# A change to a kernel

A Trainium2 kernel in raw Bass. Each change is traced through the code before it is run; then its result is given, and at the end why.

## The inputs

From the reference program:

~~~python
D_MODEL = 1024
BATCH = 1
SEQ = 512
DEPTH = 1
CONV_CH = D_MODEL
CONV_WIDTH = 31
N_HEADS = 16
HEAD_DIM = 64
ATTN_DIM = N_HEADS * HEAD_DIM
DILATION_GROUPS = ((128, 1), (512, 4), (2048, 16))
ATTN_BLOCK = 128
D_FF = 2816
FFN_CONV_WIDTH = 3
EPS = 1e-6
SPLITS = (2 * CONV_CH, 2 * CONV_CH + ATTN_DIM, 2 * CONV_CH + 2 * ATTN_DIM, 2 * CONV_CH + 3 * ATTN_DIM)
IN_COLS = 2 * CONV_CH + 3 * ATTN_DIM + 2 * D_MODEL
DEPTH_2 = 2
CHUNK = 64
Q_BLOCK = 128
N_MIXERS = 3
HEAD_DIM_2 = D_MODEL // N_HEADS
INNER = N_HEADS * HEAD_DIM_2
IDX_HEADS = 8
IDX_DIM = 64
TOPK_MAX = 256
DIFF_HEADS = N_HEADS // 2
DIFF_DIM = HEAD_DIM_2
ROPE_THETA = 10000.0
LN_EPS = 1e-5
RMS_EPS = 1e-5
ALPHA = (2.0 * DEPTH_2) ** 0.25
BETA = (8.0 * DEPTH_2) ** -0.25
A_IN = 4 * INNER + IDX_HEADS * IDX_DIM + IDX_HEADS + IDX_DIM
B_IN = 4 * INNER
C_IN = 4 * INNER
_drawn_inputs = setup_inputs
def setup_inputs(seed=0):
    out = dict(first_inputs(seed))
    for name, value in second_inputs(seed + 1).items():
        if name != "x":
            out[name + "_2"] = value
    return out
def setup_inputs(seed=0):
    import zlib
    import numpy as np
    out = dict(_drawn_inputs(seed))
    spreads = {}
    factors = {'gate_b': 8.0, 'conv_b': 3.847, 'q_norm_g': 3.914, 'k_norm_g': 3.407, 'ffn_conv_b': 3.867}
    for name, (base, spread) in spreads.items():
        noise = np.random.default_rng([zlib.crc32(name.encode()), seed]).standard_normal(out[name].shape)
        drawn = base * np.exp(spread * noise) if base else spread * noise
        out[name] = __import__('jax').numpy.asarray(drawn.astype(out[name].dtype))
    for name, factor in factors.items():
        out[name] = (out[name] * factor).astype(out[name].dtype)
    return out
~~~

## The kernel

This version passes the check below. Parts that the changes do not touch are left out, as marked.

~~~python
from contextlib import ExitStack
import concourse.bass as bass
import numpy as np
from concourse import mybir
F32 = mybir.dt.float32
F32R = mybir.dt.float32r
ALU = mybir.AluOpType
ACT = mybir.ActivationFunctionType
AX = mybir.AxisListType
P = 128
SEQ = 512
TT = SEQ // P
D = 1024
KT = D // P
HEADS = 16
HD = 64
PAIRS = HEADS // 2
CW = 31
# ... lines 19 to 23 left out
CHUNK = 64
EPS = 1e-6
LN_EPS = 1e-5
ALPHA = 4.0 ** 0.25
SLAB = KT * P
SLOTS = 4
BIG = 1e30
MARK = -3e38
# ... lines 32 to 37 stand in the diff
    ("qk_b", 2), ("v_b", 8), ("stick", 3 * PAIRS - 2), ("out_b", 8),
]
SLAB0, _n = {}, 0
for _name, _count in PHASES:
    SLAB0[_name] = _n
    _n += _count
SLABS = _n
SLAB_END = {name: SLAB0[name] + count for name, count in PHASES}
TILES = [
    ("glu", 16), ("qkv", 20), ("early", 4), ("v_tail", 4), ("conv_out", 8), ("gates", 12), ("attn_out", 8), ("w_out", 8),
    ("up", 2 * FT), ("down", 8), ("idx", 6), ("q2", 8), ("x_idx", 5), ("kv2", 16), ("g2", 8), ("out_a", 8),
    ("qk_b", 2), ("v_b", 8), ("stick", 3 * PAIRS - 2), ("out_b", 8),
]
TILE0, _n = {}, 8
for _name, _count in TILES:
    TILE0[_name] = _n
# ... lines 54 to 67 left out
def quarters(fill, first):
    at, out = 4 * first, {}
    for i, row in enumerate(fill):
# ... lines 71 to 74 left out
A_QUARTERS, A_SLABS = quarters(A_FILL, 0)
B_QUARTERS, B_SLABS = quarters(B_FILL, B_EARLY)
A_GATES = [(0, 0), (1, 4), (0, 1), (0, 2), (1, 5), (0, 3), (0, 4), (1, 6), (0, 5), (0, 6), (1, 7), (0, 7)]
assert A_SLABS == 16 - A_EARLY == len(A_GATES) and B_SLABS == 8
def slabs_done(table, i, q):
    return [n for n, part in table[i, q] if part == 3]
PROB_AT = [0, P, 3 * P, 6 * P]
PT_BLOCKS = 13
# ... lines 83 to 90 stand in the diff
              cos=TT * 32, sin=TT * 32)
SMALL = dict(ln_g=KT, ln_b=KT, g1=KT, gate_b=2 * KT, conv_b=KT, conv_g=KT, qg=1, kg=1, g2=KT, conv_w=KT * CW,
             fw=2 * FT * FCW, fb=2 * FT)
def columns(widths):
    at, out = 0, {}
    for name, w in widths.items():
        out[name] = slice(at, at + w)
        at += w
    return out, at
C_AT, C_W = columns(CONSTS)
S_AT, S_W = columns(SMALL)
def program(nc, x, wstream, consts, small, lnv, out):
    with ExitStack() as ctx:
        def fixed(name, shape, dt=F32):
            return ctx.enter_context(nc.sbuf_tensor(name, shape, dt))
        sems = {}
        def sem(name):
            if name not in sems:
                sems[name] = ctx.enter_context(nc.semaphore(name))
            return sems[name]
        PSUM = ctx.enter_context(nc.psum_tensor("PSUM", [P, 8, SEQ], F32))
        W_HI = fixed("W_HI", [P, SLOTS, SLAB], F32R)
# ... lines 113 to 131 stand in the diff
        with nc.sbuf_tensor("O_HI", [P, TT, D], F32R) as O_HI:
            with nc.sbuf_tensor("O_LO", [P, TT, D], F32R) as O_LO:
                pass
        QKV = tmp("QKV", [P, 3, TT, D])
        with nc.sbuf_tensor("HEAD_BIAS", [P, 2, SEQ], F32) as HEAD_BIAS:
            pass
        with nc.sbuf_tensor("TRIANGLE", [P, 3, P], F32R) as TRIANGLE:
            with nc.sbuf_tensor("REST_EVEN", [P, 2, 3 * P], F32) as REST_EVEN:
                pass
        MASK = tmp("MASK", [P, MB_W])
        conv = scope.enter_context(ExitStack())
# ... lines 143 to 149 stand in the diff
        QK_SQ = conv.enter_context(nc.sbuf_tensor("QK_SQ", [P, 2, D], F32))
        CONV_HI = conv.enter_context(nc.sbuf_tensor("CONV_HI", [P, KT, SEQ], F32R))
        CONV_SQ = CONV_IN[:, :, 0:SEQ]
        conv.close()
        att = scope.enter_context(ExitStack())
        def attention_buffer(name, shape, dt=F32):
            return att.enter_context(nc.sbuf_tensor(name, shape, dt))
# ... lines 157 to 166 left out
        att.close()
        ix = scope.enter_context(ExitStack())
        def index_buffer(name, shape, dt=F32):
            return ix.enter_context(nc.sbuf_tensor(name, shape, dt))
# ... lines 171 to 181 left out
        ix.close()
        stick = scope.enter_context(ExitStack())
        def stick_buffer(name, shape, dt=F32):
            return stick.enter_context(nc.sbuf_tensor(name, shape, dt))
        STICK_QK_HI = stick_buffer("STICK_QK_HI", [P, 2, 2, SEQ], F32R)
        STICK_QK_LO = stick_buffer("STICK_QK_LO", [P, 2, 2, SEQ], F32R)
        STICK_V = stick_buffer("STICK_V", [P, TT, 2, P], F32R)
        STICK_V_PARTS = STICK_V[:, :, :, :].rearrange("p t h (a d) -> p t (h a) d", d=HD)
        STICK_V_HI, STICK_V_LO = STICK_V_PARTS[:, :, 0:4:3, :], STICK_V_PARTS[:, :, 1:3, :]
        LOW_PRODUCTS = stick_buffer("LOW_PRODUCTS", [P, SEQ])
        TAKEN = stick_buffer("TAKEN", [P, 2, 10 * P])
        REST_ODD = stick_buffer("REST_ODD", [P, 2, SEQ])
        with nc.sbuf_tensor("NORM_GAINS", [P, 2, D], F32) as NORM_GAINS:
            pass
        WT_HI = stick_buffer("WT_HI", [P, 2, PT_BLOCKS, P], F32R)
        WT_LO = stick_buffer("WT_LO", [P, 2, PT_BLOCKS, P], F32R)
        norm_stats = stick_buffer("norm_stats", [P, TT, 2, 6])
        mean_var = stick_buffer("mean_var", [P, TT, 2])
        stick.close()
        scope.close()
# ... lines 202 to 209 stand in the diff
        def rest(q):
            return REST_ODD if q % 2 else REST_EVEN
        def wt_block(wt, q):
            return wt[:, 0:2, q:4 * q + 1:3, :]
        def wt_turned(q):
            n = (q + 1) * P
            if q < 2:
# ... lines 217 to 222 left out
        def o_part(k):
            return slice(k * P, (k + 1) * P)
# ... lines 225 to 228 left out
        tile_free = sem("tile_free")
        def cst(name):
            return CONST[:, C_AT[name]]
        def sml(name):
            return SMALLS[:, S_AT[name]]
        ident = cst("ident")
        st_q, st_k = qscale[:, 0:1], sml("kg")
# ... lines 236 to 243 left out
        def after(eng, name, count):
            if count > 0:
                eng.wait_ge(sem(name), count)
# ... lines 247 to 249 left out
        block = ctx.enter_context(nc.Block())
        @block.sync
        def _(sp):
            for t in range(TT):
                sp.dma_start(X_TOKENS[:, t, :], x[t * P:(t + 1) * P, :]).then_inc(x_in[t], 16)
            sp.dma_start(CONST[:, :], consts).then_inc(const_in, 16)
            sp.dma_start(SMALLS[:, :], small).then_inc(const_in, 16)
            sp.wait_ge(tile_free, TILE0["attn_out"] + 8)
            sp.dma_start(RESIDUAL, x.rearrange("(t p) d -> p t d", p=P)).then_inc(sem("res_in"), 16)
            for t in range(TT):
                parts = 2 if t == TT - 1 else 1
                for n in range(parts):
                    c = slice(n * D // parts, (n + 1) * D // parts)
                    sp.wait_ge(sem("normed"), TT + t + n + 1)
                    sp.dma_start(out[t * P:(t + 1) * P, c], RESIDUAL[:, t, c]).then_inc(sem("stored"), 16)
            sp.wait_ge(sem("stored"), 16 * (TT + 1))
        @block.gpsimd
        def _(pool):
            def remainder(n):
# ... lines 269 to 271 left out
                else:
                    pool.wait_ge(w_hi_in[r], 16 * (n // SLOTS + 1))
                    pool.tensor_scalar(W_LO[:, r, :], W_HI[:, r, :].bitcast(F32), -1.0, 0.0, ALU.mult, ALU.add)\
                        .then_inc(w_neg, 1)
                    pool.wait_ge(w_neg, n + 1 if n < ACT_NEGATED.start else n + 1 - len(ACT_NEGATED))
                pool.dma_start(W_LO[:, r, :], wstream[n], accum_op=ALU.add).then_inc(w_lo_in[r], 16)
            pool.memset(zero[:, :], 0.0).then_inc(sem("filled"), 1)
# ... lines 279 to 286 left out
        def _(pe):
# ... lines 288 to 293 left out
            def transpose_x(name, src, ready):
                for t in range(TT):
                    pe.wait_ge(*ready(t))
# ... lines 297 to 300 left out
            def turn_scaled(scaled, free):
                for c in range(2):
                    if c:
                        pe.wait_ge(tile_free, free)
                    for t in range(TT):
                        if c == 0:
                            pe.wait_ge(sem("x_scaled"), scaled + t + 1)
                        for k in range(4 * c, 4 * c + 4):
                            mm = pe.transpose(PSUM[:, k, t * P:(t + 1) * P], X_TOKENS[:, t, k * P:(k + 1) * P], ident)
# ... lines 310 to 313 left out
            def f_phase(name, ready, hi=lambda k: X_HI[:, k, :], lo=lambda k: X_LO[:, k, :], upper=0, wide=False):
                s0, t0 = SLAB0[name], TILE0[name]
                def turn(i, first):
                    for j in range(4):
# ... lines 318 to 320 left out
                        if wide:
                            pe.wait_ge(tile_free, t0 + max(0, 4 * i + j - 7))
                        else:
                            pe.wait_ge(tile_free, t0 - upper if first else t0 + 4 * i + j - 3)
# ... lines 325 to 334 left out
            def t_half(bank, s0, kts, hi, lo, free, ready=None, tokens=None, aside=None, slabs=None):
                pe.wait_ge(tile_free, free)
                banks = bank if isinstance(bank, tuple) else range(bank, bank + TT)
                def products(n, t):
                    s = (s0 + n) % SLOTS
                    for kk in range(2):
                        k = 2 * n + kk
                        if ready and t == 0:
                            ready(k)
                        a, w = slice(t * P, (t + 1) * P), slice(kk * SEQ, (kk + 1) * SEQ)
                        lh, ll = (hi[:, t, o_part(k)], lo[:, t, o_part(k)]) if hi is O_HI else (hi[:, k, a], lo[:, k, a])
                        mm = mm3(PSUM[:, banks[t], :], lh, ll, W_HI[:, s, w], W_LO[:, s, w], k == 0, k == kts - 1)
                    return mm
                def slab(n):
                    s = (s0 + n) % SLOTS
                    slab_ready(s0 + n)
                    for kk in range(2):
                        k = 2 * n + kk
                        if ready:
                            ready(k)
                        for t in range(TT):
                            a, w = slice(t * P, (t + 1) * P), slice(kk * SEQ, (kk + 1) * SEQ)
                            lh, ll = (hi[:, t, o_part(k)], lo[:, t, o_part(k)]) if hi is O_HI else (hi[:, k, a], lo[:, k, a])
                            mm = mm3(PSUM[:, banks[t], :], lh, ll, W_HI[:, s, w], W_LO[:, s, w], k == 0, k == kts - 1)
                    mm.then_inc(slab_done, 1)
                for n in slabs or range(kts // 2 - (2 if tokens else 0)):
                    if aside and n == aside[0]:
                        aside[1]()
                    slab(n)
                if tokens:
                    for t in range(TT):
                        for n in (kts // 2 - 2, kts // 2 - 1):
                            if t == 0:
                                slab_ready(s0 + n)
                            mm = products(n, t)
                            if t == TT - 1:
                                mm.then_inc(slab_done, 1)
                        if t < TT - 1:
                            mm.then_inc(sem(tokens), 1)
            def t_phase(name, ready=None, kts=KT, hi=X_HI, lo=X_LO, first_bank=0, ahead=0, tokens=None, aside=None):
                s0, t0, n = SLAB0[name], TILE0[name], kts // 2
                t_half(first_bank, s0, kts, hi, lo, t0 - ahead, ready)
                t_half(4 - first_bank, s0 + n, kts, hi, lo, t0, tokens=tokens, aside=aside)
            def t_loop(name, turns):
                s0, t0 = SLAB0[name], TILE0[name]
                pe.wait_ge(tile_free, t0)
# ... lines 381 to 383 left out
            def slab_quarter(n, part, s0, bank, free):
                s = (s0 + n) % SLOTS
                if part == 0:
                    slab_ready(s0 + n)
                    pe.wait_ge(tile_free, free)
                for k in range(2 * part, 2 * part + 2):
                    w = slice(k * P, (k + 1) * P)
                    mm = mm3(PSUM[:, bank, :], W_HI[:, s, w], W_LO[:, s, w], X_HI[:, k, :], X_LO[:, k, :],
                             k == 0, k == KT - 1)
                if part == 3:
                    mm.then_inc(slab_done, 1)
            def softmax_attention(a, name, table, early):
                s0, t0 = SLAB0[name], TILE0[name]
                def fill(i, q):
                    for n, part in table[i, q]:
                        slab_quarter(n, part, s0, SLAB_BANK, t0 + (n - 1 if early and n == early else n))
# ... lines 400 to 407 left out
                def scores(i, q):
                    par, n, c = i % 2, (q + 1) * P, slice(q * P, (q + 1) * P)
                    if q == 0:
                        after(pe, f"{a}_qk_lo", 2 * i + 2)
                    after(pe, f"{a}_biased", 2 * (4 * i + q) - 2)
                    for part in range(3):
                        l, r = (QK_LO if part == 2 else QK_HI), (QK_LO if part == 1 else QK_HI)
                        for h in range(2):
                            d = slice(h * HD, (h + 1) * HD)
                            mm = pe.matmul(PSUM[:, SCORE_BANK[q % 2][h], 0:n], l[d, par, 0, c], r[d, par, 1, 0:n],
                                           start=part == 0, stop=part == 2)
                    mm.then_inc(sem(f"{a}_scores"), 1)
                def turn_p(i, q):
                    after(pe, f"{a}_exp", 8 * i + 2 * q + 2)
                    for h in range(2):
# ... lines 423 to 433 left out
                        for kb in range(q + 1):
                            k = PROB_AT[q] + kb * P
                            mm = pe.transpose(PSUM[:, bank, at + kb * P:at + (kb + 1) * P], PROBS[:, h, k:k + P], ident)
                        if q > 1 or h == 1:
                            mm.then_inc(sem(f"{a}_pturned"), 1)
                def turn_inverse(i):
                    after(pe, f"{a}_spread", i + 1)
                    after(pe, f"{a}_o", i)
                    if early:
                        pe.wait_ge(tile_free, t0 + early)
# ... lines 444 to 446 left out
                def values(i):
# ... lines 448 to 450 left out
                    for h in range(2):
                        for kb in range(TT):
                            r = slice(4 * kb, 3 * kb + 4)
                            mm = mm3(PSUM[:, OUT_BANK, kb * P:], V_HI[:, kb, h, :], V_LO[:, kb, h, :],
                                     PT_HI[:, h, r, :].rearrange("p b q -> p (b q)"),
                                     PT_LO[:, h, r, :].rearrange("p b q -> p (b q)"),
                                     h == 0 and kb == 0, h == 1 and kb == TT - 1)
                    mm.then_inc(sem(f"{a}_pv"), 1)
                for n in range(early):
                    for part in range(4):
                        slab_quarter(n, part, s0, (SLAB_BANK, OUT_BANK)[n], t0)
# ... lines 462 to 466 left out
                for i in range(PAIRS):
                    scores(i, 0)
                    if i:
                        turn_p(i - 1, 2)
                    fill(i, 0)
                    scores(i, 1)
# ... lines 473 to 475 left out
                    fill(i, 1)
                    scores(i, 2)
                    fill(i, 2)
# ... lines 479 to 482 left out
                    scores(i, 3)
                    turn_p(i, 0)
                    turn_p(i, 1)
                    fill(i, 3)
                turn_p(PAIRS - 1, 2)
                fill(PAIRS, 0)
                turn_p(PAIRS - 1, 3)
                turn_inverse(PAIRS - 1)
                fill(PAIRS, 1)
# ... lines 492 to 500 stand in the diff
                        after(pe, "c_qk_lo", 2 * i + 2)
                    after(pe, "c_taken", 4 * i + q)
                    for part in range(3):
                        l, r = (STICK_QK_LO if part == 2 else STICK_QK_HI), (STICK_QK_LO if part == 1 else STICK_QK_HI)
                        for h in range(2):
                            d = slice(h * HD, (h + 1) * HD)
                            pe.matmul(PSUM[:, STICK_SCORE_BANK[h], 0:n], l[d, par, 0, c], r[d, par, 1, 0:n],
                                      start=part == 0, stop=False, skip_group_check=True)
                    for half in range(2):
                        for h in range(2):
                            d, at = slice(h * HD, (h + 1) * HD), q * P + half * HD
                            mm = pe.matmul(PSUM[:, STICK_SCORE_BANK[h], at:at + HD], TRIANGLE[d, 1 + half, :], TRIANGLE[d, 0, d],
                                           start=False, stop=half == 1, skip_group_check=True)
                    mm.then_inc(sem("c_scores"), 1)
                def turn_w(i, q):
                    after(pe, "c_weights", 4 * i + q + 1)
                    after(pe, "c_wt_lo", 4 * i + (0, 0, 2, 3)[q])
                    for h in range(2):
                        bank, at = (TURN_BANK[q], h * (q + 1) * P) if q < 2 else (TURN_BANK[h], 0)
                        for kb in range(q + 1):
                            k = PROB_AT[q] + kb * P
                            mm = pe.transpose(PSUM[:, bank, at + kb * P:at + (kb + 1) * P], TAKEN[:, h, k:k + P], ident)
                    mm.then_inc(sem("c_wturned"), 1)
# ... lines 524 to 544 stand in the diff
                    if i:
                        turn_w(i - 1, 3)
                    fill(i, 1)
                    scores(i, 2)
                    fill(i, 2)
                    if i:
                        values(i - 1)
                    turn_w(i, 0)
                    turn_w(i, 1)
                    scores(i, 3)
                    fill(i, 3)
                turn_w(PAIRS - 1, 2)
                s0, t0 = SLAB0["out_b"], TILE0["out_b"]
# ... lines 558 to 568 stand in the diff
            f_phase("glu", x_ready("n1"))
            t_loop("qkv", 2)
            t_half(0, SLAB0["qkv"] + 16, KT, X_HI, X_LO, TILE0["qkv"] + 12)
            for n in range(A_EARLY):
                for part in range(4):
                    slab_quarter(n, part, SLAB0["early"], 4 + n, TILE0["early"] - 4)
            pe.wait_ge(tile_free, TILE0["early"])
            pe.wait_ge(sem("conv_sum"), KT - 1)
            pe.matmul(PSUM[:, 0, :], cst("ones"), CONV_SQ[:, 0, :], start=True, stop=True).then_inc(sem("conv_ms"), 1)
            t_half(4, SLAB0["v_tail"], KT, X_HI, X_LO, TILE0["v_tail"])
            f_phase("conv_out", lambda k: pe.wait_ge(sem("conv_lo"), k + 1), lambda k: CONV_HI[:, k, :],
                    lambda k: CONV_LO[:, k, :], upper=4)
            pe.wait_ge(tile_free, TILE0["gates"])
            softmax_attention("a", "gates", A_QUARTERS, 0)
            f_phase("attn_out", lambda k: pe.wait_ge(sem("a_ol"), k + 1), lambda k: O_HI[:, :, o_part(k)],
                    lambda k: O_LO[:, :, o_part(k)], wide=True)
            t_phase("w_out", x_ready("mix"), ahead=4, tokens="w_out_token")
            turn_scaled(TT, TILE0["up"])
            f_phase("up", x_ready("n2"))
            def turn_residual(ks, bank, ready):
                pe.wait_ge(tile_free, ready)
                for t in range(TT):
                    for k in ks:
                        mm = pe.transpose(PSUM[:, bank + k - ks[0], t * P:(t + 1) * P], RESIDUAL[:, t, k * P:(k + 1) * P], ident)
                        if t == TT - 1:
                            mm.then_inc(sem("x_turned"), 1)
            t_phase("down", lambda k: pe.wait_ge(sem("u_lo"), k + 1 + CREDIT), FT, FFN_HI, FFN_LO, first_bank=4,
                    tokens="down_token", aside=(4, lambda: turn_residual(range(0, 4), 4, TILE0["down"] + 4)))
            s0, t0 = SLAB0["idx"], TILE0["idx"]
            t_half(4, s0, KT, X_HI, X_LO, t0 - 4, x_ready("n3", 3),
                   aside=(1, lambda: turn_residual(range(4, 8), 0, TILE0["down"] + 8)))
            s, n = (s0 + 4) % SLOTS, IH + HD
            slab_ready(s0 + 4)
            for k in range(KT):
                w = slice(k * n, (k + 1) * n)
# ... lines 604 to 606 left out
            s0, t0, i0 = SLAB0["q2"], TILE0["q2"], TILE0["idx"]
            t_half(4, s0, KT, X_HI, X_LO, i0 + 4)
            pe.wait_ge(tile_free, i0 + 5)
            for t in range(TT):
                mm = pe.transpose(PSUM[:, 1, t * n:(t + 1) * n], INDEX_KW_T[0:n, t * P:(t + 1) * P],
                                  CONST[0:n, C_AT["ident"].start:C_AT["ident"].start + n])
            mm.then_inc(sem("i_kw"), 1)
            t_half(0, s0 + 4, KT, X_HI, X_LO, t0)
            pe.wait_ge(tile_free, TILE0["x_idx"])
# ... lines 616 to 622 left out
            pe.wait_ge(tile_free, TILE0["x_idx"] + 5)
            for u in range(3 * IH):
                qb, h = u // IH + 1, u % IH
                r = slice(h % 2 * HD, h % 2 * HD + HD)
# ... lines 627 to 632 left out
            t_phase("out_a", lambda k: pe.wait_ge(sem("b_ol"), k + 1), hi=O_HI, lo=O_LO, tokens="out_a_token")
            turn_scaled(2 * TT, TILE0["qk_b"])
            ready = x_ready("n4", 1)
            for j in range(2):
                s = (SLAB0["qk_b"] + j) % SLOTS
                slab_ready(SLAB0["qk_b"] + j)
                for k in range(KT):
                    w = slice(k * P, (k + 1) * P)
                    ready(k)
# ... lines 642 to 645 left out
            t_half(4, s0, KT, X_HI, X_LO, TILE0["qk_b"])
            after(pe, "c_qk_lo", 2)
            t_half(0, s0 + 4, KT, X_HI, X_LO, TILE0["qk_b"])
# ... lines 649 to 651 left out
        def _(act):
            def copy_x(name, scale):
                act.wait_ge(slab_done, X_FREE[name])
                for k in range(KT):
                    act.wait_ge(sem("x_turned"), X_TURNS[name] + k + 1)
                    act.activation(X_HI[:, k, :], PSUM[:, k, :], ACT.Copy,
                                   scale=scale[:, k:k + 1] if scale is not None else 1.0).then_inc(sem("x_hi"), 1)
            def root_mean_squares(src, scratch, nth, ready):
                for t in range(TT):
                    act.wait_ge(*ready(t))
                    act.activation(scratch[:, t, :], src[:, t, :], ACT.Square, accum_out=row_ms[:, t:t + 1])\
                        .then_inc(sem("squares"), 1)
                    act.wait_ge(sem("squares"), TT * nth + t + 1)
                    act.activation(row_ms[:, 4 + t:5 + t], row_ms[:, t:t + 1], ACT.Sqrt, scale=1.0 / D, bias=eps[:, 0:1])\
                        .then_inc(sem("root"), 1)
            def load_root_table():
                act.activation(warm[:, :], zero[:, :], ACT.Sqrt).then_inc(sem("warmed"), 1)
            def copy_tokens(name, j0, turns=None, first_bank=0):
                s0 = SLAB0[name]
                turns = turns or PHASE_SLABS[name] // 8
                for i in range(0, turns):
                    for c in range(2):
                        act.wait_ge(slab_done, s0 + 8 * i + 4 * c + 4)
                        for t in range(TT):
                            dst = QKV[:, bass.ds(i + j0, 1), t, c * SEQ:(c + 1) * SEQ]
                            bank = (first_bank + 4 * c) % 8 + t
                            act.activation(dst, PSUM[:, bank:bank + 1, :], ACT.Copy).then_inc(tile_free, 1)
            def attention(a, sq, sk, name, table, early):
# ... lines 680 to 697 left out
                def pt_hi(i, q, h=None):
# ... lines 699 to 706 left out
                    act.activation(dst, src, ACT.Copy).then_inc(sem(f"{a}_pt_hi"), 1)
# ... lines 708 to 713 left out
                def inverse_t(i):
                    after(act, "a_iturned", i + 1)
                    after(act, "a_o", i)
                    act.activation(INVERSE[:, :], PSUM[:, OUT_BANK, :], ACT.Copy).then_inc(sem("a_it"), 1)
                def out_hi(i):
                    after(act, f"{a}_o", i + 1)
                    act.activation(O_HI[:, :, o_part(i)], QKV[:, 1, :, o_part(i)], ACT.Copy).then_inc(sem(f"{a}_oh"), 1)
                def gate(n):
                    act.wait_ge(slab_done, s0 + n + 1)
                    if a == "a":
                        half, tile = A_GATES[n]
                        if half:
                            act.activation(GATE_B[:, tile, :], PSUM[:, SLAB_BANK, :], ACT.Tanh, scale=0.5,
                                           bias=half_gate_b[:, KT + tile:KT + tile + 1]).then_inc(tile_free, 1)
                        else:
                            after(act, "a_gated", tile)
                            act.activation(GATE_TANH[:, 0, :], PSUM[:, SLAB_BANK, :], ACT.Tanh, scale=0.5,
                                           bias=half_gate_b[:, tile:tile + 1]).then_inc(tile_free, 1)
# ... lines 732 to 802 left out
            def negate(n):
                r = n % SLOTS
                act.wait_ge(w_hi_in[r], 16 * (n // SLOTS + 1))
                act.activation(W_LO[:, r, :], W_HI[:, r, :].bitcast(F32), ACT.Copy, scale=-1.0).then_inc(sem("w_neg_act"), 1)
# ... lines 807 to 817 left out
            def conv_square(k):
                act.wait_ge(sem("conv_step"), 2 * CW * (k // 2 + 1))
# ... lines 820 to 831 left out
            def conv_silu():
# ... lines 833 to 838 left out
                for k in range(KT):
                    act.wait_ge(sem("conv_silu"), k + 1)
                    act.activation(CONV_HI[:, k, :], CONV[:, k, :], ACT.Copy).then_inc(sem("conv_hi"), 1)
            act.wait_ge(sem("half_bias"), 1)
            for n in range(A_EARLY):
                act.wait_ge(slab_done, SLAB0["early"] + n + 1)
                act.activation(GATE_B[:, n, :], PSUM[:, 4 + n, :], ACT.Tanh, scale=0.5,
                               bias=half_gate_b[:, KT + n:KT + n + 1]).then_inc(tile_free, 1)
            conv_silu()
            act.wait_ge(slab_done, SLAB0["v_tail"] + 4)
            for t in range(TT):
                act.activation(QKV[:, 2, t, SEQ:], PSUM[:, 4 + t, :], ACT.Copy).then_inc(tile_free, 1)
            act.wait_ge(sem("q_ms"), 1)
            act.activation(head_ms[:, :, :], head_ms[:, :, :], ACT.Sqrt).then_inc(sem("q_root"), 1)
            for i in range(0, 2):
                for j in range(4):
                    act.wait_ge(slab_done, SLAB0["conv_out"] + 4 * i + j + 1)
                    act.activation(GATE_A[:, bass.ds(4 * i + j, 1), :], PSUM[:, j:j + 1, :], ACT.Copy)\
# ... lines 857 to 859 left out
            for k in range(KT):
                act.wait_ge(sem("mixed"), k + 1)
                act.activation(X_HI[:, k, :], GATE_A[:, k, :], ACT.Copy, scale=0.5).then_inc(sem("x_hi"), 1)
            load_root_table()
            root_mean_squares(RESIDUAL, X_TOKENS, 1, lambda t: (tile_free, TILE0["w_out"] + TT + t + 1))
# ... lines 865 to 867 left out
            for i in range(0, FT // 2):
                for m in range(2):
                    for v in range(2):
                        act.wait_ge(slab_done, s0 + 4 * i + 2 * m + v + 1)
                        need(act, "u_lo", 2 * i + m - 1)
                        act.activation(FFN_CONV[:, 2 * m + v, :], PSUM[:, 2 * m + v, :], ACT.Identity,
                                       scale=SMALLS[:, bass.ds(i * 12 + (S_AT["fw"].start + (2 * m + v) * 3 + 2), 1)],
                                       bias=SMALLS[:, bass.ds(i * 4 + (S_AT["fb"].start + 2 * m + v), 1)])\
# ... lines 876 to 879 left out
                for m in range(2):
                    need(act, "u_mul", 2 * i + m + 1)
                    act.activation(FFN_HI[:, bass.ds(2 * i + m, 1), :], FFN_CONV[:, 2 * m + 1:2 * m + 2, :], ACT.Copy)\
                        .then_inc(sem("u_hi"), 1)
            act.wait_ge(slab_done, X_FREE["n3"])
            for k in range(KT):
                act.wait_ge(sem("x_turned"), X_TURNS["n3"] + k + 1)
                act.activation(X_HI[:, k, :], PSUM[:, (k + 4) % KT, :], ACT.Copy).then_inc(sem("x_hi"), 1)
            s0 = SLAB0["idx"]
            act.wait_ge(slab_done, s0 + 4)
            for t in range(TT):
                act.activation(INDEX_Q[:, t, :], PSUM[:, 4 + t, :], ACT.Copy).then_inc(tile_free, 1)
            act.wait_ge(slab_done, s0 + 5)
            act.activation(INDEX_KW_T[0:IH + HD, :], PSUM[0:IH + HD, 0, :], ACT.Copy).then_inc(tile_free, 1)
            act.wait_ge(sem("i_kw"), 1)
            act.activation(INDEX_KW[:, :, :], PSUM[:, 1, 0:TT * (IH + HD)].rearrange("p (t n) -> p t n", t=TT),
                           ACT.Copy).then_inc(tile_free, 1)
            copy_tokens("q2", 0, first_bank=4)
            for k in range(TT + 1):
                act.wait_ge(sem("i_turned"), k + 1)
                dst = INDEX_Q_T[:, k, :] if k < TT else INDEX_K_T[:, :]
                act.activation(dst, PSUM[:, k, :], ACT.Copy).then_inc(tile_free, 1)
# ... lines 902 to 919 left out
            def stick_qk_hi(i, j, slab, bank):
                act.wait_ge(slab_done, slab + 1)
                after(act, "c_scores", 4 * i - 4)
                act.activation(STICK_QK_HI[:, i % 2, j, :], PSUM[:, bank, :], ACT.Copy, scale=(HD ** -0.5, 1.0)[j])\
# ... lines 924 to 926 left out
            act.wait_ge(tile_free, TILE0["v_b"])
            copy_tokens("v_b", 2, first_bank=4)
            s0 = SLAB0["stick"]
# ... lines 930 to 937 left out
            def wt_hi(i, q):
                after(act, "c_wturned", 4 * i + q + 1)
                after(act, "c_pv", i)
                act.activation(wt_block(WT_HI, q), wt_turned(q), ACT.Copy).then_inc(sem("c_wt_hi"), 1)
            def stick_v_hi(i):
                after(act, "c_pv", i)
                act.activation(STICK_V_HI, QKV[:, 2, :, o_part(i)].rearrange("p t (h d) -> p t h d", d=HD), ACT.Copy)\
                    .then_inc(sem("c_v_hi"), 1)
            def low_products(i):
                after(act, "c_pv", i + 1)
# ... lines 948 to 954 stand in the diff
            def slabs(i, q):
                for n in slabs_done(STICK_QUARTERS, i, q):
                    pair, kind = (n // 3, n % 3) if n < 3 * PAIRS - 3 else (PAIRS - 1, 2)
                    if kind < 2:
                        stick_qk_hi(pair + 1, kind, s0 + n, STICK_SLAB_BANK[n % 2])
                    else:
                        act.wait_ge(slab_done, s0 + n + 1)
# ... lines 962 to 973 stand in the diff
                slabs(i, 1)
                taken(i, 2)
                slabs(i, 2)
                if i:
                    low_products(i - 1)
                wt_hi(i, 0)
                wt_hi(i, 1)
# ... lines 981 to 983 left out
                slabs(i, 3)
# ... lines 985 to 991 left out
        def _(dve):
# ... lines 993 to 1002 left out
            def rms_scale(src, dst, nth, t):
                dve.wait_ge(sem("root"), TT * nth + t + 1)
                dve.reciprocal(row_ms[:, 4 + t:5 + t], row_ms[:, 4 + t:5 + t]).then_inc(sem("inv_root"), 1)
                dve.wait_ge(sem("inv_root"), TT * nth + t + 1)
                dve.tensor_scalar(dst[:, t, :], src[:, t, :], row_ms[:, 4 + t:5 + t], None, ALU.mult)\
# ... lines 1008 to 1014 left out
            def add_residual(name, c, t, first_bank=0):
                token_done(name, c, t)
                r = RESIDUAL[:, t, c * SEQ:(c + 1) * SEQ]
                bank = (first_bank + 4 * c) % 8 + t
                dve.tensor_tensor(r, PSUM[:, bank, :], r, ALU.add).then_inc(tile_free, 1)
            def attention(a, sq, sk, bias, name, table, early):
                t0 = TILE0[name]
                def head_bias(i):
                    after(dve, "a_biased", 8 * i)
                    for h in range(2):
                        dve.scalar_tensor_tensor(HEAD_BIAS[:, h, :], cst("dist"), cst("slopes")[:, 2 * i + h:2 * i + h + 1],
                                                 cst("nlnw"), ALU.mult, ALU.add).then_inc(sem("a_hb"), 1)
# ... lines 1027 to 1032 left out
                def v_lo(i):
                    if i == 0:
                        after(dve, f"{a}_v_zero", 4)
                    for h in range(2):
                        d = slice(h * HD, (h + 1) * HD)
# ... lines 1038 to 1045 left out
                def biased(i, q):
# ... lines 1047 to 1049 left out
                    for h in range(2):
                        if a == "a" and q == 0:
                            after(dve, "a_hb", 2 * i + h + 1)
                        dve.tensor_tensor_reduce(PROBS[:, h, PROB_AT[q]:PROB_AT[q] + n], PSUM[:, SCORE_BANK[q % 2][h], 0:n],
                                                 bias(q, h), 1.0, 3e38, ALU.add, ALU.min,
                                                 soft_stats[:, 0, q, h:h + 1]).then_inc(sem(f"{a}_biased"), 1)
                def pt_lo(i, q, h=None):
                    after(dve, f"{a}_pt_hi", pt_count(i, q, 1 if h is None else h))
                    n = (q + 1) * P
                    both = slice(0, 2) if h is None else h
# ... lines 1060 to 1065 left out
                def gate(n):
                    if a == "a":
# ... lines 1068 to 1070 left out
                        dve.wait_ge(tile_free, t0 + n + 1)
                        g = GATE_A[:, tile, :]
                        dve.scalar_tensor_tensor(g, GATE_TANH[:, 0, :], 1.0, g, ALU.add, ALU.mult).then_inc(sem("a_gated"), 1)
# ... lines 1074 to 1083 left out
                def inverse_gate(i):
                    after(dve, "b_iturned", i + 1)
                    after(dve, "b_gated", i + 1)
                    dve.tensor_tensor(INVERSE[:, :], PSUM[:, OUT_BANK, :], GATE_A[:, i, :], ALU.mult).then_inc(sem("b_it"), 1)
# ... lines 1088 to 1165 left out
            def layer_part(name, nth, c, t):
# ... lines 1167 to 1169 left out
                dve.scalar_tensor_tensor(r, r, ALPHA, PSUM[:, bank, :], ALU.mult, ALU.add).then_inc(tile_free, 1)
                dve.wait_ge(tile_free, f0 + 4 * c + t + 1)
                dve.bn_stats(norm_stats[:, t, c, :], r).then_inc(sem("stats"), 1)
            def layer_variance(nth, t):
# ... lines 1174 to 1176 left out
                dve.tensor_scalar(mean_var[:, t, 1:2], mean_var[:, t, 1:2], LN_EPS, None, ALU.add).then_inc(sem("variance"), 1)
# ... lines 1178 to 1194 left out
            dve.memset(eps[:, :], EPS).then_inc(sem("filled"), 1)
            dve.memset(CONV_IN[:, :, 0:CW - 1], 0.0).then_inc(sem("padded"), 1)
# ... lines 1197 to 1199 left out
            dve.tensor_scalar(half_gate_b[:, :], sml("gate_b"), 0.5, None, ALU.mult).then_inc(sem("half_bias"), 1)
# ... lines 1201 to 1208 left out
            for i in range(0, KT // 2):
                dve.wait_ge(tile_free, TILE0["glu"] + 4 * i + 4)
# ... lines 1211 to 1213 left out
                for tap in range(CW):
                    for m in range(2):
# ... lines 1216 to 1218 left out
                        if tap == 0:
                            b = SMALLS[:, bass.ds(2 * i + (S_AT["conv_b"].start + m), 1)]
                            dve.wait_ge(sem("glu_mul"), 2 * i + m + 1)
                            dve.tensor_scalar(acc, src, w, b, ALU.mult, ALU.add).then_inc(step, 1)
                        else:
                            dve.wait_ge(step, 2 * CW * i + 2 * tap + m - 1)
                            dve.scalar_tensor_tensor(acc, src, w, acc, ALU.mult, ALU.add).then_inc(step, 1)
# ... lines 1226 to 1228 left out
            def head_squares(j, tiles=range(TT)):
                dve.wait_ge(tile_free, TILE0["qkv"] + 8 * j + 8)
                for t in tiles:
# ... lines 1232 to 1237 left out
                    dve.tensor_reduce(head_ms[:, n, :], QK_SQ[:, n % 2, :].rearrange("p (h e) -> p h e", e=HD),
                                      AX.X, ALU.add).then_inc(sem("q_ss"), 1)
# ... lines 1240 to 1272 left out
            for k in range(KT):
# ... lines 1274 to 1278 left out
                dve.tensor_tensor(g, g, GATE_B[:, k, :], ALU.add).then_inc(sem("mixed"), 1)
# ... lines 1280 to 1327 left out
            dve.wait_ge(tile_free, TILE0["idx"] + 4)
            for t in range(TT):
                rope(INDEX_Q[:, t, :], IH, trig("cos", t), trig("sin", t), t).then_inc(sem("rope_step"), 1)
            dve.wait_ge(tile_free, TILE0["idx"] + 6)
# ... lines 1332 to 1348 left out
            for u in range(3 * IH):
# ... lines 1350 to 1353 left out
                dve.scalar_tensor_tensor(acc, INDEX_RELU[:, u % 4, 0:(qb + 1) * P], INDEX_W[:, qb, h:h + 1], acc, ALU.mult,
                                         ALU.add).then_inc(sem("i_acc"), 1)
# ... lines 1356 to 1370 left out
            dve.wait_ge(tile_free, TILE0["kv2"] + 8)
# ... lines 1372 to 1380 left out
            def scaled(t):
                inverse_deviation(1, t)
                dve.tensor_scalar(X_TOKENS[:, t, :], RESIDUAL[:, t, :], mean_var[:, t, 0:1], mean_var[:, t, 1:2],
# ... lines 1384 to 1410 left out
            def weights(i, q):
# ... lines 1412 to 1414 left out
                for h in range(2):
                    dve.tensor_tensor_scan(r[:, h, n - 1::-1], r[:, h, n - 1::-1], zero[:, 0:1].to_broadcast([P, n]), 1.0,
                                           ALU.mult, ALU.add).then_inc(sem("c_rest"), 1)
# ... lines 1418 to 1421 left out
            def wt_lo(i, q):
                after(dve, "c_wt_hi", 4 * i + q + 1)
                dve.tensor_tensor(wt_block(WT_LO, q), wt_turned(q), wt_block(WT_HI, q).bitcast(F32), ALU.subtract)\
                    .then_inc(sem("c_wt_lo"), 1)
            def stick_v_lo(i):
                after(dve, "c_v_hi", i + 1)
                dve.tensor_tensor(STICK_V_LO, QKV[:, 2, :, o_part(i)].rearrange("p t (h d) -> p t h d", d=HD),
                                  STICK_V_HI.bitcast(F32), ALU.subtract).then_inc(sem("c_v_lo"), 1)
            def slabs(i, q):
                for n in slabs_done(STICK_QUARTERS, i, q):
                    pair, kind = (n // 3, n % 3) if n < 3 * PAIRS - 3 else (PAIRS - 1, 2)
                    if kind < 2:
                        stick_qk_lo(pair + 1, kind, STICK_SLAB_BANK[n % 2])
                    else:
                        after(dve, "c_gate", pair + 1)
                        g = GATE_A[:, pair, :]
                        dve.tensor_tensor(g, PSUM[:, STICK_SLAB_BANK[n % 2], :], g, ALU.mult).then_inc(sem("c_gated"), 1)
                        after(dve, "c_gated", pair + 1)
                        dve.sem_inc(tile_free, 1)
            def stick_output(i):
# ... lines 1442 to 1448 stand in the diff
                dve.tensor_tensor(QKV[:, 1, :, o_part(i)], LOW_PRODUCTS[:, :].rearrange("p (t q) -> p t q", q=P),
                                  GATE_A[:, i, :].rearrange("p (t q) -> p t q", q=P), ALU.mult).then_inc(sem("c_o"), 1)
            def stick_out_lo(i):
# ... lines 1452 to 1466 stand in the diff
                slabs(i, 2)
                if i:
                    stick_output(i - 1)
                wt_lo(i, 0)
                wt_lo(i, 1)
                weights(i, 3)
                if i:
                    stick_out_lo(i - 1)
                slabs(i, 3)
            stick_v_lo(PAIRS - 1)
# ... lines 1477 to 1480 left out
            for t in range(TT):
                layer_part("out_b", 2, 0, t)
            for t in range(TT):
                layer_part("out_b", 2, 1, t)
# ... lines 1485 to 1513 left out
def weight_stream(i):
# ... lines 1515 to 1518 left out
    stick = np.stack([q[1:], k[1:], g[:-1]], axis=1).reshape(-1, P, SLAB)
    qkv, gates = t_slabs(w_in[:, 2 * D:5 * D]), (f(w_in[:, 5 * D:6 * D]), f(w_in[:, 6 * D:7 * D]))
    parts = [
# ... lines 1522 to 1525 left out
        t_slabs(wa[:, 4096:4608]), np.pad(rest, ((0, 0), (0, 0), (0, SLAB - KT * 72))),
        t_slabs(wa[:, 0:D]), t_slabs(wa[:, D:3 * D]), f(wa[:, 3 * D:4 * D]), t_slabs(i["w_out_a_2"][0]),
        q[:1], k[:1], t_slabs(wb[:, 2 * D:3 * D]), stick, g[-1:],
# ... lines 1529 to 1560 left out
~~~

## The check

Each version is built for the chip and then run in the instruction-level simulator with its race detector on. The run must end, and the outputs must be finite and agree with the reference within bounds. A version can fail by a data race, a semaphore race, a deadlock, NaN or inf, wrong values, a read of memory that it has not written, or a refusal by the build. The simulator fills memory that was never written with NaN and refuses most reads of bytes that still belong to an earlier tile. The race detector takes semaphore waits and drains, with what follows from them, as order. Queue order serves between TensorE's matmuls and transposes, except in the row-tile case below; on another engine it does not order a compute instruction's write after an earlier compute instruction's read, whatever the distance. It also counts as data races, when nothing orders them, two engines on one PSUM bank and 32-partition quadrant, reads included; two matmuls from different row tiles of one tiling mode into one bank and quadrant; and two Pool instructions in which different Q7 cores both read or both write the same 16 partitions, the cores being counted from each operand's start partition. A wait on an engine's compute instruction covers its earlier compute instructions. Most reads of SBUF or PSUM bytes last written under another tensor's name are refused, padding included.

## Change 1, to the kernel above

~~~diff
--- before.py
+++ after.py
@@ -32,6 +32,7 @@
 CREDIT = 8
 SCORE_BANK, TURN_BANK, SLAB_BANK, OUT_BANK = ((0, 1), (2, 3)), (4, 5), 6, 7
 CONV_STEPS = KT * CW
+AREA = 29984
 PHASES = [
     ("glu", 2 * KT), ("qkv", 20), ("early", 4), ("v_tail", 4), ("conv_out", 8), ("gates", 12), ("attn_out", 8), ("w_out", 8),
     ("up", 2 * FT), ("down", FT), ("idx", 5), ("q2", 8), ("kv2", 16), ("g2", 8), ("out_a", 8),
@@ -83,8 +84,10 @@
 MB_AT = {1: 0, 2: 256, 3: 640}
 MB_W = 1152
 STICK_SCORE_BANK, STICK_OUT_BANK, STICK_SLAB_BANK = (0, 1), (2, 3), (6, 7)
-OUT_B_BANKS = (0, 1, 6, 7), (2, 3, 4, 5)
-STICK_FILL = 6 * [[4, 4, 0, 4]] + [[4, 4, 0, 0], [4, 2, 0, 2]]
+OUT_B_BANKS = (0, 1, 2, 3), (4, 5, 6, 7)
+def stick_out_bank(i):
+    return STICK_OUT_BANK if i < PAIRS - 1 else STICK_SLAB_BANK
+STICK_FILL = [[4, 2, 2, 4]] + 5 * [[4, 4, 0, 4]] + [[4, 4, 0, 2], [2, 2, 0, 2]]
 STICK_QUARTERS, STICK_SLABS = quarters(STICK_FILL, 0)
 assert STICK_SLABS == 3 * PAIRS - 2
 CONSTS = dict(ident=P, ones=P, dist=SEQ, nlnw=SEQ, slopes=HEADS, chunk=P, nbig=2 * P,
@@ -113,19 +116,6 @@
         W_LO = fixed("W_LO", [P, SLOTS, SLAB], F32R)
         X_HI = fixed("X_HI", [P, KT, SEQ], F32R)
         X_LO = fixed("X_LO", [P, KT, SEQ], F32R)
-        GATE_A = fixed("GATE_A", [P, KT, SEQ])
-        GATE_B = fixed("GATE_B", [P, KT, SEQ])
-        CONST = fixed("CONST", [P, C_W])
-        SMALLS = fixed("SMALLS", [P, S_W])
-        zero = fixed("zero", [P, 1])
-        eps = fixed("eps", [P, 1])
-        warm = fixed("warm", [P, 1])
-        half_gate_b = fixed("half_gate_b", [P, 2 * KT])
-        row_ms = fixed("row_sums", [P, 2 * TT])
-        qscale = fixed("qscale", [P, 1])
-        X_SCALED = GATE_B[:, :, :].rearrange("p k s -> p (k s)").rearrange("p (t d) -> p t d", t=TT)
-        RESIDUAL = GATE_B[:, :, :].rearrange("p k s -> p (k s)").rearrange("p (t d) -> p t d", t=TT)
-        X_TOKENS = GATE_A[:, :, :].rearrange("p k s -> p (k s)").rearrange("p (t d) -> p t d", t=TT)
         scope = ExitStack()
         def tmp(name, shape, dt=F32):
             return scope.enter_context(nc.sbuf_tensor(name, shape, dt))
@@ -143,7 +133,7 @@
         with nc.sbuf_tensor("CONV_IN", [P, KT, SEQ + CW - 1], F32) as CONV_IN:
             pass
         CONV_LO = conv.enter_context(nc.sbuf_tensor("CONV_LO", [P, KT, SEQ], F32R))
-        conv.enter_context(nc.sbuf_tensor("pad", [P, KT, CW - 1], F32))
+        conv.enter_context(nc.sbuf_tensor("pad", [P, KT, CW + 1], F32))
         CONV = conv.enter_context(nc.sbuf_tensor("CONV", [P, KT, SEQ], F32))
         CONV_ROOT = conv.enter_context(nc.sbuf_tensor("CONV_ROOT", [P, 2, SEQ], F32))
         head_ms = conv.enter_context(nc.sbuf_tensor("head_ms", [P, 2 * TT, HEADS], F32))
@@ -202,8 +192,22 @@
         ffn = ExitStack()
         FFN_HI = ffn.enter_context(nc.sbuf_tensor("FFN_HI", [P, FT, SEQ], F32R))
         FFN_LO = ffn.enter_context(nc.sbuf_tensor("FFN_LO", [P, FT, SEQ], F32R))
+        ffn.close()
+        fixed("AREA", [P, AREA])
+        GATE_A = fixed("GATE_A", [P, KT, SEQ])
+        GATE_B = fixed("GATE_B", [P, KT, SEQ])
+        CONST = fixed("CONST", [P, C_W])
+        SMALLS = fixed("SMALLS", [P, S_W])
+        zero = fixed("zero", [P, 1])
+        eps = fixed("eps", [P, 1])
+        warm = fixed("warm", [P, 1])
+        half_gate_b = fixed("half_gate_b", [P, 2 * KT])
+        row_ms = fixed("row_sums", [P, 2 * TT])
+        qscale = fixed("qscale", [P, 1])
+        X_SCALED = GATE_B[:, :, :].rearrange("p k s -> p (k s)").rearrange("p (t d) -> p t d", t=TT)
+        RESIDUAL = GATE_B[:, :, :].rearrange("p k s -> p (k s)").rearrange("p (t d) -> p t d", t=TT)
+        X_TOKENS = GATE_A[:, :, :].rearrange("p k s -> p (k s)").rearrange("p (t d) -> p t d", t=TT)
         FFN_CONV = GATE_A[:, 0:4, :]
-        ffn.close()
         O_T = QKV[:, 0, :, :].rearrange("p t d -> p (t d)").rearrange("p (k s) -> p k s", k=KT)
         def x_tile(buf, k):
             return buf[:, k, :].rearrange("p (t q) -> p t q", q=P)
@@ -492,9 +496,9 @@
                 values(PAIRS - 1)
             def stick_attention():
                 s0, t0 = SLAB0["stick"], TILE0["stick"]
-                def fill(i, q):
-                    for n, part in STICK_QUARTERS[i, q]:
-                        slab_quarter(n, part, s0, STICK_SLAB_BANK[n % 2], t0 + max(n - 1, 0))
+                def fill(i, q, some=slice(None)):
+                    for n, part in STICK_QUARTERS[i, q][some]:
+                        slab_quarter(n, part, s0, STICK_SLAB_BANK[n % 2], t0 + n - 1 if n else t0 - 4)
                 def scores(i, q):
                     par, n, c = i % 2, (q + 1) * P, slice(q * P, (q + 1) * P)
                     if q == 0:
@@ -524,21 +528,24 @@
                 def values(i):
                     after(pe, "c_wt_lo", 4 * i + 4)
                     after(pe, "c_v_lo", i + 1)
-                    after(pe, "c_o", i)
+                    after(pe, "c_add", 2 * i)
+                    if i == PAIRS - 1:
+                        pe.wait_ge(tile_free, t0 + STICK_SLABS)
                     for h in range(2):
                         for kb in range(TT):
                             r = slice(4 * kb, 3 * kb + 4)
                             for part in (WT_HI, WT_LO):
-                                mm = pe.matmul(PSUM[:, STICK_OUT_BANK[h], kb * P:], STICK_V[:, kb, h, :],
+                                mm = pe.matmul(PSUM[:, stick_out_bank(i)[h], kb * P:], STICK_V[:, kb, h, :],
                                                part[:, h, r, :].rearrange("p b q -> p (b q)"),
                                                start=kb == 0 and part is WT_HI, stop=kb == TT - 1 and part is WT_LO)
                     mm.then_inc(sem("c_pv"), 1)
-                pe.wait_ge(tile_free, t0 - 4)
-                fill(0, 0)
+                fill(0, 0, slice(2))
                 pe.wait_ge(tile_free, t0)
+                scores(0, 0)
+                fill(0, 0, slice(2, None))
                 for i in range(PAIRS):
-                    scores(i, 0)
                     if i:
+                        scores(i, 0)
                         turn_w(i - 1, 2)
                         fill(i, 0)
                     scores(i, 1)
@@ -558,11 +565,15 @@
                 def ready(k):
                     pe.wait_ge(sem("c_ol"), k + 1)
                 pe.wait_ge(sem("c_taken"), 4 * PAIRS)
-                t_half(OUT_B_BANKS[0], s0, KT, O_HI, O_LO, t0, ready, slabs=(0,))
+                pe.wait_ge(sem("c_add"), 2 * PAIRS - 2)
+                free = TILE0["stick"]
+                t_half(OUT_B_BANKS[0], s0, KT, O_HI, O_LO, free, ready, slabs=(0,))
                 turn_w(PAIRS - 1, 3)
-                t_half(OUT_B_BANKS[0], s0, KT, O_HI, O_LO, t0, ready, slabs=(1,))
+                t_half(OUT_B_BANKS[0], s0, KT, O_HI, O_LO, free, ready, slabs=(1,))
                 values(PAIRS - 1)
-                t_half(OUT_B_BANKS[0], s0, KT, O_HI, O_LO, t0, ready, slabs=(2, 3))
+                t_half(OUT_B_BANKS[0], s0, KT, O_HI, O_LO, free, ready, slabs=(2, 3))
+                pe.wait_ge(sem("c_add"), 2 * PAIRS)
+                pe.wait_ge(sem("c_wt_lo"), 4 * PAIRS)
                 t_half(OUT_B_BANKS[1], s0 + KT // 2, KT, O_HI, O_LO, t0, tokens="out_b_token")
             pe.wait_ge(const_in, 32)
             transpose_x("n1", X_SCALED, lambda t: (sem("x_scaled"), t + 1))
@@ -948,7 +959,7 @@
                 after(act, "c_o", i)
                 for h in range(2):
                     d, other = slice(h * HD, (h + 1) * HD), slice((1 - h) * HD, (2 - h) * HD)
-                    act.activation(LOW_PRODUCTS[d, :], PSUM[other, STICK_OUT_BANK[h], :], ACT.Copy).then_inc(sem("c_low"), 1)
+                    act.activation(LOW_PRODUCTS[d, :], PSUM[other, stick_out_bank(i)[h], :], ACT.Copy).then_inc(sem("c_low"), 1)
             def stick_out_hi(i):
                 after(act, "c_o", i + 1)
                 act.activation(O_HI[:, :, o_part(i)], QKV[:, 1, :, o_part(i)], ACT.Copy).then_inc(sem("c_oh"), 1)
@@ -962,12 +973,11 @@
                         act.activation(GATE_A[:, pair, :], PSUM[:, STICK_SLAB_BANK[n % 2], :], ACT.Sigmoid)\
                             .then_inc(sem("c_gate"), 1)
             act.wait_ge(sem("normed"), TT)
-            slabs(0, 0)
             for i in range(PAIRS):
                 taken(i, 0)
                 if i:
                     wt_hi(i - 1, 2)
-                    slabs(i, 0)
+                slabs(i, 0)
                 taken(i, 1)
                 if i:
                     wt_hi(i - 1, 3)
@@ -1442,7 +1452,7 @@
                 for h in range(2):
                     d = slice(h * HD, (h + 1) * HD)
                     after(dve, "c_low", 2 * i + h + 1)
-                    dve.tensor_tensor(LOW_PRODUCTS[d, :], PSUM[d, STICK_OUT_BANK[h], :], LOW_PRODUCTS[d, :], ALU.add)\
+                    dve.tensor_tensor(LOW_PRODUCTS[d, :], PSUM[d, stick_out_bank(i)[h], :], LOW_PRODUCTS[d, :], ALU.add)\
                         .then_inc(sem("c_add"), 1)
                 after(dve, "c_add", 2 * i + 2)
                 after(dve, "c_gated", i + 1)
@@ -1452,15 +1462,15 @@
                 after(dve, "c_oh", i + 1)
                 dve.tensor_tensor(O_LO[:, :, o_part(i)], QKV[:, 1, :, o_part(i)], O_HI[:, :, o_part(i)].bitcast(F32),
                                   ALU.subtract).then_inc(sem("c_ol"), 1)
-            slabs(0, 0)
             for i in range(PAIRS):
                 weights(i, 0)
                 if i:
                     wt_lo(i - 1, 2)
-                    slabs(i, 0)
+                slabs(i, 0)
+                if i:
+                    stick_v_lo(i - 1)
                 weights(i, 1)
                 if i:
-                    stick_v_lo(i - 1)
                     wt_lo(i - 1, 3)
                 slabs(i, 1)
                 weights(i, 2)
~~~

### Trace

1. Hunks in order.
   - `AREA = 29984` is a new constant.
   - `OUT_B_BANKS` becomes (0,1,2,3),(4,5,6,7). `stick_out_bank(i)` gives (2,3) for i<7 and (6,7) for i=7. `STICK_FILL` gets new quarter counts.
   - The fixed buffers from GATE_A to qscale, with the views RESIDUAL and X_TOKENS, move behind an `AREA` tensor. `pad` widens from CW-1 to CW+1. `ffn.close()` moves up.
   - `fill` takes a slice, and slab 0 waits for `t0 - 4`.
   - `values` waits on `c_add`, and the last pair also on `tile_free`.
   - `scores(0, 0)` now comes between two halves of slab 0.
   - The out_b tail gets new banks and waits.
   - ACT and DVE reads use `stick_out_bank`. `slabs(0, 0)` follows `taken(0,0)` / `weights(0,0)`. `stick_v_lo(i-1)` precedes `weights(i,1)`.

2. Do the temporaries fit under AREA? AREA is 29984*4 = 119936 B.
   - QKV is 49152 and MASK 4608, together 53760.
   - conv is CONV_LO 16384, pad 1024, CONV 16384, CONV_ROOT 4096, head_ms 512, QK_SQ 8192, CONV_HI 16384: 62976, for a sum of 116736.
   - stick is 8192+8192+4096+2048+10240+4096+13312+13312+192+32 = 63712, for a sum of 117472.
   - ffn is 90112.
   - The att and ix declarations are left out. The uses of att buffers suggest two of 8192, two of 4096, 10240, two of 13312 and two of 2048, which is 65536 plus statistics. 119936-53760 = 66176 leaves 640 for those, so AREA looks like the old peak.

3. Does the total fit?
   - The four W/X buffers are 65536, AREA 119936, the gates 32768, CONST 1936*4 = 7744, SMALLS 490*4 = 1960, and the small ones 112.
   - The sum is 228056 B, against 229376 physical.
   - The Trainium skill's SBUF page names about 208 KiB usable after descriptor scratch. The passing code already holds at least 65536+32768+9816+117472 = 225592, so this kernel is built with a smaller reserve. Growth is at most 2464 B, and about zero if att is the peak. The limit itself is not printed.

4. Names and bytes. AREA is never written, so it owns no bytes. FFN_CONV is now built after GATE_A exists. CONV_IN needs 8*542*4 = 17344 and CONV starts at 17408, so CONV clears it. The shift moves CONV to CONV_HI by 64 B against the att buffers; the declarations there are left out.

5. Fill counts. Rows sum to 12, then 5 of 12, then 10 and 6: 88 = 4*22, so the assert holds. Slab 0 is in (0,0), slab 1 in (0,1) and (0,2), slab 2 in (0,3). For i=1..5 slab 3i is in q0, 3i+1 in q1, 3i+2 in q3. Slabs 18 and 19 are in (6,0) and (6,1), slab 20 in (6,3) and (7,0), slab 21 in (7,1) and (7,3). Pair i+1's q and k slabs end before `scores(i+1,0)`. Pair 6's gate (20) ends in (7,0), before `stick_output(6)`.

6. Is slab 0 too early on bank 6? `t0 - 4` equals four of the eight v_b tiles. `copy_tokens("v_b", 2, first_bank=4)` frees banks 4-7 first, then 0-3. Bank 6 is free. Slab 1 (bank 7) waits for t0. Slab n waits for t0+n-1, which is slab n-2 freed. For slab 20 this is t0+19, after slab 18; for slab 21 it is t0+20, after slab 19.

7. Does the opening deadlock? PE runs parts 0 and 1 of slab 0, waits for tile_free t0 (ACT has done v_b by then), and runs `scores(0,0)` on `c_qk_lo` 2, already awaited inside v_b. ACT's `taken(0,0)` needs c_scores 1, which no longer depends on slab 0's end. Then parts 2 and 3 raise slab_done, and ACT and DVE `slabs(0,0)` follow. `scores(0,1)` needs c_taken 1. Slab 1 is evacuated in `slabs(0,2)` on both engines, after `taken(0,2)`, whose scores PE issues before part 3. PE's `fill(0,3)` needs t0+1, given by DVE `slabs(0,0)`. No cycle. The waits before the first read of TRIANGLE are the same set as before.

8. Moved `stick_v_lo(i-1)`. It waits for c_v_hi i. The call of `stick_v_hi` is in left-out lines. The only gaps in ACT's loop are after `low_products(i-1)`, which waits for c_pv i. Values of pair i-1 need its low parts, so its high-part call must stand in trip i-1. It is therefore queued before `taken(i,0)`, and DVE's earlier place can be met. The overwrite of STICK_V_LO is ordered: `stick_v_hi(i-1)` waits for c_pv i-1, and v_lo waits for v_hi.

9. Does `c_add` 2i protect the output banks as `c_o` i did? Both adds of pair i-1 read the PSUM banks, each after `c_low` 2(i-1)+h+1. So c_add 2i covers ACT's two reads and DVE's two. The later multiply reads only LOW_PRODUCTS and GATE_A, and `low_products` keeps its wait on c_o i. For i=0, t0 freed banks 2 and 3. Middle trip i=3: c_add 6 comes from three outputs. That is closed.

10. Last pair in banks 6 and 7. `values(7)` waits for tile_free t0+22. Slab 20 is read from bank 6 and slab 21 from bank 7, both by ACT's Sigmoid and DVE's multiply, and `dve.sem_inc(tile_free, 1)` follows a wait on c_gated. Fill(7,3) is queued before and DVE's `slabs(7,3)` lies inside the loop, so the wait ends. Both readers switch to `stick_out_bank(i)`.

11. First half of out_b in banks 0-3, with free = TILE0["stick"].
    - Banks 0 and 1 were last read by `taken(7,3)`; c_taken 32 closes it.
    - Banks 2 and 3 were last read by pair 6's adds; c_add 14 closes it, through c_low 14.
    - c_add 14 comes from `stick_output(6)` in trip 7, after `values(6)`. It does not need `values(7)`.
    - `turn_w(7,3)` uses banks 4,5 and `values(7)` 6,7, so the three open uses are disjoint. Slab groups (0), (1), (2,3) start only at k==0.
    - c_ol 1..7 come from earlier pairs, and 8 follows `values(7)`, issued ahead of slabs 2 and 3.

12. Second half, banks 4-7. c_wt_lo 32 closes 4 and 5, since each low part waits for its high part. c_add 16 closes 6 and 7. tile_free t0 of out_b equals the 22 stick slabs, already awaited. Does DVE read the new bank map? The `bank` line in `layer_part` is left out; the old map (0,1,6,7) could not be arithmetic on c and t, so it plausibly indexes `OUT_B_BANKS`.

13. New operands keep their shapes and partitions: ACT and DVE read PSUM, PE writes [128,512] per bank. Row tiles: `scores` use different banks for the two halves, and full-row matmuls come into 0 and 1 only after c_taken.

14. Weighing. Every printed order closes. What remains is the unseen att layout against the 64-byte shift, and the space limit. The riskiest new access is `values(7)` in banks 6 and 7, closed by `pe.wait_ge(tile_free, t0 + STICK_SLABS)`, with `pe.wait_ge(sem("c_add"), 2 * PAIRS)` closing its own reuse. A pass is expected.

Verdict before the run: it passes the check (chance of passing: 82 in 100).

### Result

The version deadlocked.

~~~text
DeadlockException: Deadlock detected!
simulate(): machine quiescent with 39 timeline(s) still parked — deadlock:
  core 0 I-11918: parked on SemWait { wait: SyncWait { sync_type: semaphore, id: 174, ant_name: Some("c_pv"), wait_mode: sem_ge_imm, wait_value: Some(8), wait_reg: None }, receive_overhead_ns: 4 }
  core 0 I-1369: parked on SemWait { wait: SyncWait { sync_type: semaphore, id: 114, ant_name: Some("slab_done"), wait_mode: sem_ge_imm, wait_value: Some(226), wait_reg: None }, receive_overhead_ns: 8 }
  core 0 I-14800: parked on SemWait { wait: SyncWait { sync_type: semaphore, id: 223, ant_name: Some("c_low"), wait_mode: sem_ge_imm, wait_value: Some(15), wait_reg: None }, receive_overhead_ns: 7 }
  core 0 I-61: parked on SemWait { wait: SyncWait { sync_type: semaphore, id: 117, ant_name: Some("normed"), wait_mode: sem_ge_imm, wait_value: Some(5), wait_reg: None }, receive_overhead_ns: 0 }
  core 0 I-9849: parked on SemWait { wait: SyncWait { sync_type: semaphore, id: 115, ant_name: Some("tile_free"), wait_mode: sem_ge_imm, wait_value: Some(245), wait_reg: None }, receive_overhead_ns: 29 }
[cut]
~~~

## Trying a fix

PE's line is `tile_free` >= 245. From 8, the `TILES` counts put `TILE0["stick"]` at 201 and `TILE0["out_b"]` at 223, so step 10's intended bound is 201 + 22 = 223. But 245 is 223 + 22: the added wait in `values` reads `t0` when called, and `stick_attention` has by then rebound it for out_b, before `values(PAIRS - 1)`. PE stops before the last products, so `c_pv` 8 (ACT, `low_products(7)`), `c_low` 15 (DVE, `stick_output(7)`) and `normed` 5 (sync) never come. `slab_done` 226 needs out_b's third slab, likely for a weight refill. The message is cut there. The repair needs the stick base, named at the wait; renaming the tail's variables would touch more lines. `fill` also captures `t0`, but all its calls precede the rebinding.

~~~diff
--- before.py
+++ after.py
@@ -531,5 +531,5 @@
                     after(pe, "c_add", 2 * i)
                     if i == PAIRS - 1:
-                        pe.wait_ge(tile_free, t0 + STICK_SLABS)
+                        pe.wait_ge(tile_free, TILE0["stick"] + STICK_SLABS)
                     for h in range(2):
                         for kb in range(TT):
~~~

The wait becomes 223, which the 22 stick releases reach without the last `values`; banks 6 and 7 are still protected. PE had already passed the `c_wt_lo`, `c_v_lo` and `c_add` waits before it, so c_pv 8 can follow. No count or space changes. The risk left is what the stop hid: the reuse of banks 4 to 7 by out_b, and the left-out `bank` line in `layer_part`, which likely reads `OUT_B_BANKS`. A pass is likely. Chance of passing: 88 in 100.

The patched version passed the check.

The pass confirms that the wrong base in this wait was the fault, and no second fault showed; the patched version was not run on a chip. The patch cures it and gives up no part of the change. Giving out_b's base another name in the tail would also do. The refill behind `slab_done` and the `bank` line in `layer_part` were guesses at left-out lines. No run tested the `c_add` waits or `AREA` alone.

## Why change 1 failed

Python reads a closure variable at the call, not at the `def`, so the base in `values` is whichever `t0` the enclosing function holds by then. Out_b's eight tiles can raise `tile_free` only to 231, and they come after this wait.

Before the change `values` read no `t0`: the last pair used banks 2 and 3 and waited on `c_o`, so the rebinding was harmless.

A chip would hang too: the code's wait is unsatisfiable, a cause that the Trainium skill's page on debugging hangs names.

The trace in hindsight. Step 10 is wrong. It says "`values(7)` waits for tile_free t0+22" and "so the wait ends", taking `t0` as stick's base from the first line of `stick_attention`. It looked at when the tiles are freed but never put a number on the wait or asked which `t0` is bound at the call.

Step 12 treats `t0` as out_b's in the same tail, so the two steps disagree. The unchanged line `s0, t0 = SLAB0["out_b"], TILE0["out_b"]` is printed just before the tail. `free = TILE0["stick"]`, written out in step 11's hunk, also hints that `t0` no longer holds that base.

Step 14's "Every printed order closes" is false for the same reason, and it names this wait as the line that closes the riskiest access. Step 11's "8 follows `values(7)`" holds only if `values(7)` can run, as it does in the patched version.

To carry over. When a change makes a nested function read an outer variable such as `t0`, or rebinds one that it reads, find every rebinding of that name before each call. Work the wait out as a number at each call and compare it with the most the semaphore can reach without anything that follows the wait.
